# A change to a kernel

A Trainium2 kernel in Tile. Each change is traced through the code before it is run; then its result is given, and at the end why.

## The inputs

From the reference program:

~~~python
D_MODEL = 1024
BATCH = 1
SEQ = 256
DEPTH = 1
D_RNN = 1024
RNN_BLOCKS = 16
RNN_BW = D_RNN // RNN_BLOCKS
CONV_W = 4
LRU_C = 8.0
N_HEADS = 16
N_KV = 4
HEAD_DIM = 64
GROUP = N_HEADS // N_KV
WINDOW = 128
BLOCK_Q = 128
Q_DIM = N_HEADS * HEAD_DIM
KV_DIM = N_KV * HEAD_DIM
N_EXPERTS = 32
TOP_K = 4
D_FF = 1024
SWIGLU_LIMIT = 7.0
SWIGLU_ALPHA = 1.702
MOE_BLOCK = 128
EPS = 1e-6
SPLITS = (D_RNN, D_RNN, Q_DIM, KV_DIM, KV_DIM, D_MODEL, D_MODEL)
D_IN = sum(SPLITS)
kernel_name = "hybrid_rglru_swa_sink_moe_block"
_drawn_inputs = setup_inputs
def setup_inputs(seed: int = 0) -> dict:
    key = jax.random.key(seed)
    ks = jax.random.split(key, 24)
    f32 = jnp.float32
    L = DEPTH
    def nrm(k, shape, scale):
        return jax.random.normal(k, shape, f32) * scale
    def gain(k, shape):
        return 1.0 + 0.05 * jax.random.normal(k, shape, f32)
    u = jax.random.uniform(ks[12], (L, D_RNN), f32, 0.9, 0.999)
    sig = u ** (1.0 / LRU_C)
    rg_lambda = jnp.log(sig) - jnp.log1p(-sig)
    return {
        "x": nrm(ks[0], (BATCH, SEQ, D_MODEL), 1.0),
        "c": nrm(ks[1], (BATCH, D_MODEL), 1.0),
        "w_ada": nrm(ks[2], (L, D_MODEL, 6 * D_MODEL), 0.5 * D_MODEL ** -0.5),
        "b_ada": nrm(ks[3], (L, 6 * D_MODEL), 0.02),
        "norm_pre_mix": gain(ks[4], (L, D_MODEL)),
        "norm_post_mix": gain(ks[5], (L, D_MODEL)),
        "norm_pre_ffn": gain(ks[6], (L, D_MODEL)),
        "norm_post_ffn": gain(ks[7], (L, D_MODEL)),
        "w_in": nrm(ks[8], (L, D_MODEL, D_IN), D_MODEL ** -0.5),
        "b_in": nrm(ks[9], (L, D_IN), 0.02),
        "conv_w": nrm(ks[10], (L, CONV_W, D_RNN), CONV_W ** -0.5),
        "conv_b": nrm(ks[11], (L, D_RNN), 0.02),
        "rg_w_a": nrm(ks[13], (L, RNN_BLOCKS, RNN_BW, RNN_BW), RNN_BW ** -0.5),
        "rg_b_a": nrm(ks[14], (L, D_RNN), 0.02),
        "rg_w_x": nrm(ks[15], (L, RNN_BLOCKS, RNN_BW, RNN_BW), RNN_BW ** -0.5),
        "rg_b_x": nrm(ks[16], (L, D_RNN), 0.02),
        "rg_lambda": rg_lambda,
        "attn_sinks": nrm(ks[17], (L, N_HEADS), 0.5),
        "w_o_rnn": nrm(ks[18], (L, D_RNN, D_MODEL), D_RNN ** -0.5),
        "w_o_attn": nrm(ks[19], (L, Q_DIM, D_MODEL), Q_DIM ** -0.5),
        "w_out": nrm(ks[20], (L, D_MODEL, D_MODEL), D_MODEL ** -0.5),
        "router_w": nrm(ks[21], (L, D_MODEL, N_EXPERTS), D_MODEL ** -0.5),
        "router_b": nrm(ks[22], (L, N_EXPERTS), 0.01),
        "moe_w1": nrm(jax.random.fold_in(ks[23], 0), (L, N_EXPERTS, D_MODEL, 2 * D_FF), D_MODEL ** -0.5),
        "moe_b1": nrm(jax.random.fold_in(ks[23], 1), (L, N_EXPERTS, 2 * D_FF), 0.02),
        "moe_w2": nrm(jax.random.fold_in(ks[23], 2), (L, N_EXPERTS, D_FF, D_MODEL), D_FF ** -0.5),
        "moe_b2": nrm(jax.random.fold_in(ks[23], 3), (L, N_EXPERTS, D_MODEL), 0.02),
    }
def setup_inputs(seed=0):
    import zlib
    import numpy as np
    out = dict(_drawn_inputs(seed))
    spreads = {}
    factors = {'norm_post_ffn': 4.123,
     'rg_b_a': 8.0,
     'rg_b_x': 8.0,
     'attn_sinks': 4.331,
     'router_b': 3.359,
     'moe_b1': 8.0,
     'moe_b2': 8.0}
    for name, (base, spread) in spreads.items():
        noise = np.random.default_rng([zlib.crc32(name.encode()), seed]).standard_normal(out[name].shape)
        drawn = base * np.exp(spread * noise) if base else spread * noise
        out[name] = __import__('jax').numpy.asarray(drawn.astype(out[name].dtype))
    for name, factor in factors.items():
        out[name] = (out[name] * factor).astype(out[name].dtype)
    return out
~~~

## The kernel

This version passes the check below. Parts that the changes do not touch are left out, as marked.

~~~python
import math
from contextlib import ExitStack
import concourse.bass as bass
import concourse.tile as tile
from concourse import mybir
from concourse._compat import with_exitstack
F32 = mybir.dt.float32
F32R = mybir.dt.float32r
I32 = mybir.dt.int32
AF = mybir.ActivationFunctionType
OP = mybir.AluOpType
AX = mybir.AxisListType
ENG = mybir.EngineType
P = 128
D = 1024
S = 256
KC = D // P
# ... lines 18 to 31 stand in the diff
BIG = 3.0e38
VEC = {}
_o = 0
for _n, _w in (("b_ada", 48), ("n_pre_mix", 8), ("n_post_mix", 8), ("n_pre_ffn", 8), ("n_post_ffn", 8),
               ("b_xr", 8), ("b_gr", 8), ("b_q", 8), ("b_k", 2), ("b_ga_r", 8), ("b_ga_a", 8),
               ("cw0", 8), ("cw1", 8), ("cw2", 8), ("cw3", 8), ("cb", 8), ("rba", 8), ("rbx", 8), ("lam", 8)):
    VEC[_n] = (_o, _w)
    _o += _w
NVEC = _o
ROWS = {"v": (0, 256), "sink": (256, 16), "rb": (272, 32)}
NROW = 304
@with_exitstack
def tile_hybrid_block(ctx: ExitStack, tc: tile.TileContext, x_in, c, vecs, rows, w_ada, w_g1, w_qk, w_v, w_gate,
                      w_bd, w_or, w_oa, w_o, w_router, w1, b1, w2, b2, out):
    nc = tc.nc
    consts = ctx.enter_context(tc.tile_pool(name="consts", bufs=1))
    big = ctx.enter_context(tc.tile_pool(name="big", bufs=1))
    ring = ctx.enter_context(tc.tile_pool(name="ring", bufs=RING))
    sm = ctx.enter_context(tc.tile_pool(name="sm", bufs=2))
    psum = ctx.enter_context(tc.tile_pool(name="psum", bufs=1, space=bass.MemoryType.PSUM))
    before_experts = ExitStack()
    tmp = before_experts.enter_context(tc.tile_pool(name="tmp", bufs=5))
    ctx.enter_context(tc.manual_schedule())
    def wtile(src, shape, queue=nc.sync):
        t = ring.tile([P] + list(shape), F32, name="w", tag="w")
        queue.dma_start(out=t, in_=src)
        return t
    def rtile(shape, name):
        return ring.tile([P] + list(shape), F32, name=name, tag="w")
    def t2(shape=(512,), parts=P, name="t2"):
        return tmp.tile([parts] + list(shape), F32, name=name, tag="t2")
    def bank(tag, shape=(512,), parts=P):
        return psum.tile([parts] + list(shape), F32, name="bank_" + tag, tag=tag, bufs={"p": 3, "a": 5}[tag])
    x = big.tile([P, 2, D], F32, name="x", tag="x")
    cs = rtile((2, D), "cs")
    cb, sc_ = cs[:, 0], cs[:, 1]
    nc.sync.dma_start(out=cb, in_=bass.AP(tensor=c.tensor, offset=c.offset, ap=[[0, P], [1, D]]))
    for t in range(2):
        nc.sync.dma_start(out=x[:, t], in_=x_in[:, t])
    wada = [ring.tile([P, 2, D], F32, name="w", tag="w")]
    for n in range(2):
        nc.sync.dma_start(out=wada[0][:, n], in_=w_ada[0, :, n])
    vec = tmp.tile([P, NVEC], F32, name="vec", bufs=1)
    nc.scalar.dma_start(out=vec, in_=vecs)
    def v(name, j=None):
        o, w = VEC[name]
        return vec[:, o:o + w] if j is None else vec[:, o + j:o + j + 1]
    small = consts.tile([P, 8], F32, name="small")
# ... lines 80 to 83 left out
    b = bank("p")
    for _ in range(WARM):
        nc.tensor.matmul(b, zero[:, :P], zero, start=True, stop=True)
    diff = t2((P,), name="diff")
    nc.gpsimd.iota(diff, pattern=[[1, P]], base=0, channel_multiplier=-1, allow_small_or_imprecise_dtypes=True)
    ident = consts.tile([P, P], F32, name="ident")
    nc.vector.tensor_scalar(ident, diff, 0.0, None, op0=OP.is_equal)
    iota = consts.tile([P, S], F32, name="iota")
    nc.gpsimd.iota(iota, pattern=[[1, S]], base=0, channel_multiplier=0, allow_small_or_imprecise_dtypes=True)
    nd = t2((P + S,), name="nd")
    nd0, nd1 = nd[:, :P], nd[:, P:]
    nc.gpsimd.iota(nd0, pattern=[[1, P]], base=0, channel_multiplier=-1, allow_small_or_imprecise_dtypes=True)
    nc.gpsimd.affine_select(out=nd0, in_=nd0, pattern=[[-1, P]], compare_op=OP.is_ge, fill=NEG, base=0,
                            channel_multiplier=1)
    nc.gpsimd.iota(nd1, pattern=[[1, S]], base=-P, channel_multiplier=-1, allow_small_or_imprecise_dtypes=True)
    nc.gpsimd.affine_select(out=nd1, in_=nd1, pattern=[[-1, S]], compare_op=OP.is_ge, fill=NEG, base=P,
                            channel_multiplier=1)
    nc.gpsimd.affine_select(out=nd1, in_=nd1, pattern=[[1, S]], compare_op=OP.is_ge, fill=NEG, base=-1,
                            channel_multiplier=-1)
# ... lines 103 to 109 left out
    nc.vector.scalar_tensor_tensor(junk[:, 1], x[:, 1], 1.0, x[:, 1], op0=OP.mult, op1=OP.mult,
                                   accum_out=ssq[:, 1:2])
    def ada_dot(wt, n, j):
        nc.vector.scalar_tensor_tensor(wt[:, n], wt[:, n], 1.0, sc_, op0=OP.mult, op1=OP.mult,
                                       accum_out=ada[:, j:j + 1])
    rt = sm.tile([P, 2], F32, name="rs")
    nc.scalar.activation(rt, ssq, AF.Sqrt, bias=eps, scale=1.0 / D)
# ... lines 117 to 133 left out
    o_, _ = VEC["b_ada"]
# ... lines 135 to 139 left out
    def split(w, pool=True, mid=lambda: None):
        hi, lo = [ring.tile([P, 2 * D], F32R, name=n_, tag="w") for n_ in ("hi", "lo")]
# ... lines 142 to 177 left out
    for k in range(KC):
# ... lines 179 to 184 left out
        wt = rtile((2048,), "w")
# ... lines 186 to 194 left out
        if k < PLAIN:
            for f in range(16):
                nc.tensor.matmul(g1(f), wt[:, f * P:(f + 1) * P], hT[k], start=k == 0 and f % 2 == 0, stop=False,
                                 skip_group_check=True)
# ... lines 199 to 214 left out
    def mm_pair(w, z, mid, late=False):
        b = bank("p", (2, S))
        turns = [(n, i, k) for n in range(2) for i in range(3) for k in range(KC)]
        if late:
            turns.sort(key=lambda t: t[2])
        for j, (n, i, k) in enumerate(turns):
# ... lines 221 to 223 left out
            nc.tensor.matmul(b[:, n], w[n][m][:, k * P:(k + 1) * P], z[l][:, k],
                             start=k == 0 and i == 0 and (n == 0 or not late), stop=k == KC - 1 and i == 2,
                             skip_group_check=True)
# ... lines 227 to 245 left out
    def ev_gate(i, b):
        if i % 4 == 0:
            mgate[i // 4] = big.tile([P, KC, S], F32, name="mgate", tag="A" if i >= 4 else "sgr")
        for n in range(2):
            f = 2 * (i % 4) + n
            nc.scalar.activation(mgate[i // 4][:, f], b[:, n], AF.Tanh, scale=0.5,
                                 bias=v("b_ga_r" if i >= 4 else "b_ga_a", f))
# ... lines 253 to 274 left out
    def rnn_mm(u):
        xc = xcs[u]
        ba, bx = bank("a", (2, S)), bank("a", (2, S))
        for n in range(2):
            f = 2 * u + n
            for i, b in enumerate((ba, bx)):
                for h in range(2):
                    hs = slice(h * 64, (h + 1) * 64)
                    nc.tensor.matmul(b[hs, n], wbd[hs, i, f], xc[hs, n], start=True, stop=True)
        return ba, bx
    def rnn_gates(u, bb):
        _, r_, i_, a_ = unit(u)
# ... lines 287 to 299 left out
        nc.scalar.activation(z, z, AF.Sigmoid, scale=2.0 * math.sqrt(2.0 / math.pi))
# ... lines 301 to 334 left out
    def att_mm(pr, st):
        blk, gs = STEPS[st]
        n = P * (blk + 1)
        bb = [bank("a", (len(gs), n)) for _ in range(2)]
        for i, g in enumerate(gs):
            for half in range(2):
                hs = slice(half * 64, (half + 1) * 64)
# ... lines 342 to 368 left out
    def att_exp(pr, half):
        if half == 0:
            nc.scalar.activation(ess[pr], ess[pr], AF.Exp)
        for blk, gs in STEPS:
            t = att_tile(pr, half, blk, gs[0])
            for i, g in enumerate(gs):
                h = half * 4 + g
                nc.scalar.activation(t[:, i], t[:, i], AF.Exp, bias=nms[pr][:, blk, h:h + 1],
                                     accum_out=dens[pr][:, blk, h:h + 1])
# ... lines 378 to 399 left out
    def att_apply(pr, blk):
        o = bank("a", (4, P))
        for kb in range(blk + 1):
            for half in range(2):
                kv = pr * 2 + half
                nc.tensor.matmul(o[half * 64:(half + 1) * 64], vv[:, kb, kv * 64:(kv + 1) * 64], pTs[kb, half],
                                 start=kb == 0, stop=kb == blk)
        if not ya:
            ya.append(big.tile([P, KC, S], F32R, name="ya", tag="q"))
            ya.append(ring.tile([P, KC, S], F32R, name="ya", tag="w"))
        hi, lo = [t[:, pr * 4:pr * 4 + 4, blk * P:(blk + 1) * P] for t in ya]
        nc.scalar.activation(hi, o, AF.Copy)
        nc.vector.tensor_tensor(lo, o, hi, op=OP.subtract)
# ... lines 413 to 415 left out
    order = [(E // 2 + i) % E for i in range(E)]
    w_in_, whl, w1_first = {}, {}, []
    rest = [*range(8, 12), *range(16, 20), *range(12, 16), *range(20, 24)]
# ... lines 419 to 476 left out
    def merge_a(i, b):
        c_ = slice(2 * i, 2 * i + 2)
        nc.vector.scalar_tensor_tensor(mg[:, c_], mgate[0][:, c_], 1.0, b, op0=OP.add, op1=OP.mult)
    def merge_r(i, b):
        if not mgp:
            mgp.extend(big.tile([P, KC, S], F32R, name="mgp", tag=tag) for tag in ("sgr", "gr"))
        c_ = slice(2 * i, 2 * i + 2)
        t = t2((2, S))
        nc.vector.scalar_tensor_tensor(t, mgate[1][:, c_], 1.0, b, op0=OP.add, op1=OP.mult)
        nc.vector.tensor_tensor(mg[:, c_], mg[:, c_], t, op=OP.add)
        nc.scalar.activation(mgp[0][:, c_], mg[:, c_], AF.Copy)
        nc.vector.tensor_tensor(mgp[1][:, c_], mg[:, c_], mgp[0][:, c_], op=OP.subtract)
# ... lines 489 to 491 left out
    for i in range(22):
        if i == 14:
            mg = big.tile([P, KC, S], F32, name="mg", tag="h")
        mid, after = PLAN.get(i, ("", ""))
        step(i, evac[i], lambda: run(mid))
        if i == 0:
            for f in range(8):
                b_ = g1b[4 + f // 2][:, (f % 2) * S:(f % 2 + 1) * S]
                nc.vector.tensor_scalar(gr[:, f], b_, v("b_gr", f), None, op0=OP.add)
        run(after)
    nc.vector.tensor_tensor(ada[:, 16:48], ada[:, 16:48], vec[:, o_ + 16:o_ + 48], op=OP.add)
    gm, a2, gf, sh2 = ada[:, 16:24], ada[:, 32:40], ada[:, 40:48], ada[:, 24:32]
    nc.vector.tensor_tensor(gm, gm, v("n_post_mix"), op=OP.mult)
    nc.vector.scalar_tensor_tensor(a2, a2, 1.0, v("n_pre_ffn"), op0=OP.add, op1=OP.mult)
    nc.vector.tensor_tensor(gf, gf, v("n_post_ffn"), op=OP.mult)
    def spread(dst, col):
        for i in range(2):
            b = bank("p")
            for n in range(4):
                k = 4 * i + n
                nc.tensor.transpose(b[:, n * P:(n + 1) * P], col[:, k:k + 1].to_broadcast([P, P]), ident)
            nc.scalar.activation(dst(i), b, AF.Copy)
    rws = big.tile([P, 2, D], F32, name="rws", tag="h")
    b2s = [big.tile([E, 512], F32, name="b2s", tag=tag) for tag in ("k", "v")]
    for i in range(2):
        nc.scalar.dma_start(out=b2s[i], in_=b2[:, i * 512:(i + 1) * 512])
    b1t, b1r = [t2() for _ in range(2)], consts.tile([P, 2, 512], F32R, name="b1r")
    for h in range(2):
        for i in range(2):
            nc.scalar.dma_start(out=b1t[h][64 * i:64 * i + 64], in_=b1[64 * h:64 * h + 64])
    sel = consts.tile([P, 64], F32R, name="sel")
    nc.vector.tensor_tensor(sel, ident[:, 0:64], ident[:, 64:128], op=OP.add)
    sel2 = consts.tile([64, E], F32R, name="sel2")
    nc.vector.tensor_tensor(sel2, ident[:64, 0:E], ident[:64, E:2 * E], op=OP.add)
    slot = consts.tile([P, 2], F32, name="slot")
    nc.gpsimd.iota(slot[:, 0:1], pattern=[[0, 1]], base=0, channel_multiplier=1, allow_small_or_imprecise_dtypes=True)
    nc.vector.tensor_scalar(slot[:, 1:2], slot[:, 0:1], float(CAP), -float(CAP), op0=OP.is_ge, op1=OP.mult)
    nc.vector.tensor_tensor(slot[:, 0:1], slot[:, 0:1], slot[:, 1:2], op=OP.add)
    for h in range(2):
        nc.scalar.activation(b1r[:, h], b1t[h], AF.Copy)
        nc.vector.tensor_tensor(b1r[64:, h], b1t[h][64:], b1r[64:, h], op=OP.subtract)
    counts_ = t2((2, P), name="before")
    before, ones = counts_[:, 0], counts_[:, 1]
    nc.gpsimd.iota(before, pattern=[[1, P]], base=0, channel_multiplier=-1, allow_small_or_imprecise_dtypes=True)
    nc.vector.tensor_scalar(before, before, 0.0, None, op0=OP.is_gt)
    nc.vector.memset(ones, 1.0)
    ht = rtile((2, D), "ht")
    h2T = big.tile([P, 2, KC, P], F32, name="h2T", tag="A")
    lg = consts.tile([P, 2, E + 4], F32, name="lg")
    nc.gpsimd.memset(lg[:, :, E:], -BIG)
    top = consts.tile([P, 2, 8], F32, name="top")
    mk = consts.tile([P, 2, E + 4], F32, name="mk")
    gate = consts.tile([P, 2, E], F32, name="gate")
    gslot = consts.tile([P, 4], F32, name="gslot")
# ... lines 546 to 552 stand in the diff
    def w_out(t, ks):
        for h in range(2):
            for k in ks:
                w = whl[22 + k // 2][k % 2]
                mm3(mixb[t, h], [m_[:, k, t * P:(t + 1) * P] for m_ in mgp], [w_[:, halves(h)] for w_ in w], k == 0,
                    k == KC - 1)
    def square(src, t, i):
        j = t2()
        nc.scalar.activation(j, src, AF.Square, accum_out=sums[:, t, i:i + 1])
    def first_half(t, i, e=EPS):
        part = sm.tile([P, 1], F32, name="part")
        nc.vector.tensor_scalar(part, sums[:, t, i:i + 1], 1.0 / D, e, op0=OP.mult, op1=OP.add)
        return part
    def rstd2(t, i, part=None):
        part = first_half(t, i) if part is None else part
        r = sm.tile([P, 1], F32, name="rs2")
        nc.scalar.activation(r, sums[:, t, i + 1:i + 2], AF.Sqrt, bias=part, scale=1.0 / D)
        nc.vector.reciprocal(r, r)
        return r
    def residual(t, mid=lambda: None):
        m = [t2() for _ in range(2)]
        for h in range(2):
            square(mixb[t, h], t, h)
            nc.vector.tensor_tensor(m[h], mixb[t, h], rws[:, 0, halves(h)], op=OP.mult)
            if h == 0:
                part = first_half(t, 0, 4 * EPS)
        r = rstd2(t, 0, part)
        mid()
        for h in range(2):
            s = halves(h)
            nc.vector.scalar_tensor_tensor(x[:, t, s], m[h], r, x[:, t, s], op0=OP.mult, op1=OP.add)
            square(x[:, t, s], t, 2 + h)
        for h in range(2):
            s = halves(h)
# ... lines 587 to 590 left out
    def norm2(t, part, mid=lambda: None):
        mid()
        r = rstd2(t, 2, part)
        nc.vector.tensor_scalar(ht[:, t, halves(0)], ht[:, t, halves(0)], r, None, op0=OP.mult)
        nc.scalar.activation(ht[:, t, halves(1)], ht[:, t, halves(1)], AF.Copy, scale=r)
    def turn_h2(t):
        for h in range(2):
            b = bank("p", (4, P))
            for n in range(4):
                nc.tensor.transpose(b[:, n], ht[:, t, (4 * h + n) * P:(4 * h + n + 1) * P], ident)
            if h == 0:
                nc.vector.tensor_copy(h2T[:, t, 0:4], b)
            else:
                nc.scalar.activation(h2T[:, t, 4:8], b, AF.Copy)
    def shifts():
        b = bank("p", (E,))
        for k in range(KC):
            nc.tensor.matmul(b, sh2[:, k:k + 1].to_broadcast([P, P]), rw[:, k], start=k == 0, stop=k == KC - 1)
        nc.vector.tensor_tensor(row[:, 272:304], row[:, 272:304], b, op=OP.add)
    def logits(t):
        lb = bank("p", (E,))
# ... lines 612 to 614 left out
    def choose(t, lb):
        nc.vector.tensor_tensor(lg[:, t, :E], lb, row[:, 272:304], op=OP.add)
        nc.vector.max(out=top[:, t], in_=lg[:, t, :E])
        nc.vector.memset(top[:, t, 4:8], -BIG)
        nc.vector.match_replace(out=mk[:, t], in_to_replace=top[:, t], in_values=lg[:, t], imm_value=BIG)
# ... lines 620 to 627 left out
    def weigh():
# ... lines 629 to 631 left out
        for t in range(2):
            nc.vector.scalar_tensor_tensor(gate[:, t], gate[:, t], 1.0, mask[:, t], op0=OP.mult, op1=OP.mult,
                                           accum_out=den_g[:, t:t + 1])
# ... lines 635 to 638 left out
    hts = []
    def split_tokens():
        hth = big.tile([P, 2, D], F32R, name="hth", tag="q")
        htl = ring.tile([P, 2, D], F32R, name="htl", tag="w")
        for t in range(2):
            nc.scalar.activation(hth[:, t], ht[:, t], AF.Copy)
            nc.gpsimd.tensor_tensor(htl[:, t], ht[:, t], hth[:, t], op=OP.subtract)
        hts.extend((hth, htl))
    def slots(b, t, out):
        nc.vector.tensor_tensor(out, iota[:, None, 0:CAP].to_broadcast([P, 4, CAP]),
                                pos[:, t, 4 * b:4 * b + 4, None].to_broadcast([P, 4, CAP]), op=OP.is_equal)
    def gather(b, i, ts=range(2), ps=None):
        if b not in xgs:
            pms = t3("pm", (2, 4, CAP), F32R)
            for t in range(2):
                slots(b, t, pms[:, t])
            xgs[b] = (big.tile([P, KC, 4, CAP], F32, name="xg", tag="A" if b % 2 else "gr"), pms)
        xg, pms = xgs[b]
        if ps is None:
            ps = bank("p", (2, 4 * CAP))
        for n in range(2):
            f = 2 * i + n
            parts = hts or [ht]
            for t in ts:
                for j, z in enumerate(parts):
                    nc.tensor.matmul(ps[:, n], z[:, t, f * P:(f + 1) * P], pms[:, t].rearrange("p a b -> p (a b)"),
                                     start=t == 0 and n == 0 if len(ts) == 1 else t == 0 and j == 0,
                                     stop=t == 1 and j == len(parts) - 1, skip_group_check=len(ts) == 1)
        if ts[-1] == 1:
            for n in range(2):
                f = 2 * i + n
                nc.scalar.activation(xg[:, f].rearrange("p e s -> p (e s)"), ps[:, n], AF.Identity, bias=sh2[:, f:f + 1])
        return ps
    for i in range(22, 26):
# ... lines 673 to 676 left out
        if i == 22:
            shifts()
            spread(lambda i: rws[:, 0, halves(i)], gm)
        if i == 23:
            spread(lambda i: rws[:, 1, halves(i)], a2)
            nc.scalar.activation(warm, eps, AF.Sqrt)
    def keep_warm(n):
        for _ in range(n):
            nc.tensor.matmul(warm_b, ident, rws[:, 0, halves(0)], start=True, stop=True)
    b0 = order[0] // 4
    pm0 = t2((2, 4, CAP))
    w_out(0, range(4, 8))
    part = residual(0)
    norm2(0, part)
    w_out(1, range(4, 8))
    part = residual(1, lambda: turn_h2(0))
    warm_b = bank("a")
    keep_warm(KW[0])
    lb = logits(0)
    keep_warm(KW[1])
    norm2(1, part, lambda: choose(0, lb))
    number(0)
    slots(b0, 0, pm0[:, 0])
    xgs[b0] = (None, pm0)
    turn_h2(1)
    keep_warm(KW[2])
    lb = logits(1)
    pss = [gather(b0, i, (0,), bank("a", (2, 4 * CAP))) for i in range(2)]
    choose(1, lb)
    number(1)
    pss += [gather(b0, i, (0,), bank("a", (2, 4 * CAP))) for i in range(2, 4)]
# ... lines 708 to 775 stand in the diff
    def turned(li):
        n = li.shape[-1] // P
        ps = bank("p", (n, P))
        for j in range(n):
            nc.tensor.transpose(ps[:, j], li[:, j * P:(j + 1) * P], ident)
# ... lines 781 to 834 stand in the diff
        for i, z in enumerate((pos, gate)):
            for t in range(2):
                z2 = t3("gl", (2, E))
                nc.vector.tensor_copy(z2, z[:, t, None, :].to_broadcast([P, 2, E]))
                nc.tensor.transpose(ps[:, i, t * P:(t + 1) * P], z2.rearrange("p a b -> p (a b)"), ident)
        gT = t3("pm", (S,))
        nc.vector.tensor_copy(gT[:E], ps[:E, 1])
        nc.scalar.activation(bt, ps, AF.Copy)
# ... lines 843 to 855 stand in the diff
    def bias2(gT):
        for t in range(2):
            for h in range(2):
# ... lines 859 to 870 stand in the diff
            if k < KC - len(spaces):
                ts.append(wtile(w1[e, k], (2 * D,)))
            else:
                t = big.tile([P, 2 * D], F32, name="w", tag=spaces[k - KC])
                nc.sync.dma_start(out=t, in_=w1[e, k])
                ts.append(t)
        return ts
    def w2_load(e):
        ts = [wtile(w2[e, k], (2, D)) for k in range(3 if e == order[-1] else 4)]
        if e == order[-1]:
            ts.append(rtile((2, D), "w"))
# ... lines 882 to 955 stand in the diff
        if n == E - 2:
            turn(act[e], aT_p)
        combine(G, ys, ts=(0,))
# ... lines 959 to 997 stand in the diff
    def combine_last(G, ys, stop):
        for i, t, h in ((0, 0, 0), (0, 0, 1), (0, 1, 0), (1, 0, 0), (1, 0, 1), (0, 1, 1), (1, 1, 0), (1, 1, 1)):
# ... lines 1000 to 1009 stand in the diff
    def out_gain(t, h):
        nc.vector.tensor_tensor(os[:, t, h], fb[t, h], gfr[:, h], op=OP.mult)
    def out_add(t, h, r, vector=True):
        o = os[:, t, h]
        if vector:
            nc.vector.scalar_tensor_tensor(o, o, r, x[:, t, halves(h)], op0=OP.mult, op1=OP.add)
        else:
            nc.scalar.activation(o, o, AF.Copy, scale=r)
            nc.gpsimd.tensor_tensor(o, o, x[:, t, halves(h)], op=OP.add)
        (nc.sync if vector else nc.scalar).dma_start(out=out[t * P:(t + 1) * P, halves(h)], in_=o)
    out_square(0, 0)
    out_gain(0, 1)
    out_square(0, 1)
    out_gain(0, 0)
    part = first_half(0, 0)
    out_square(1, 0)
    out_gain(1, 1)
    r0 = rstd2(0, 0, part)
    part = first_half(1, 0)
    out_square(1, 1)
    out_gain(1, 0)
    out_add(0, 0, r0)
    r1_ = rstd2(1, 0, part)
    out_add(0, 1, r0, False)
    out_add(1, 0, r1_)
    out_add(1, 1, r1_)
def kernel(**inputs):
# ... lines 1037 to 1048 left out
    cut = np.cumsum([0, D, D, D, 256, 256, D, D])
# ... lines 1050 to 1052 left out
    def pairs(w):
        n = w.shape[1] // 256
        return w.reshape(KC, P, n, 2, P).transpose(2, 1, 3, 0, 4)
    ada_order = [j for k in range(8) for j in (k, 8 + k)] + list(range(16, 48))
    w_ada = a["w_ada"].T.reshape(48, P, D)[ada_order].reshape(24, 2, P, D).transpose(0, 2, 1, 3)
    vecs = np.concatenate([cols(z) for z in (
        a["b_ada"], a["norm_pre_mix"], a["norm_post_mix"], a["norm_pre_ffn"], a["norm_post_ffn"],
        bi[0], bi[1], bi[2], bi[3], bi[5], bi[6], a["conv_w"][0], a["conv_w"][1], a["conv_w"][2], a["conv_w"][3],
        a["conv_b"], a["rg_b_a"], a["rg_b_x"], a["rg_lambda"])], axis=1)
    rows = np.concatenate([bi[4], a["attn_sinks"], a["router_b"]])[None]
    bd = np.stack([a[n].reshape(KC, 2, 64, 64).transpose(1, 2, 0, 3).reshape(P, KC, 64)
                   for n in ("rg_w_a", "rg_w_x")], axis=1).reshape(P, D)
    apart = lambda z: np.concatenate([z[..., 0::2], z[..., 1::2]], axis=-1)
    arrays = {
        "x": a["x"].reshape(2, P, D).transpose(1, 0, 2),
# ... lines 1068 to 1071 left out
        "w_g1": np.concatenate([wi[0], wi[1]], axis=1).reshape(KC, P, 2048),
        "w_qk": np.concatenate([pairs(wi[3]), pairs(wi[2])], axis=0),
        "w_v": wi[4].reshape(KC, P, S).transpose(1, 0, 2),
        "w_gate": np.concatenate([pairs(wi[6]), pairs(wi[5])], axis=0),
# ... lines 1076 to 1087 left out
    args = [nc.dram_tensor(k, z.shape, F32, kind="ExternalInput").ap() for k, z in arrays.items()]
    args.append(nc.dram_tensor("out_0_dram", (S, D), F32, kind="ExternalOutput").ap())
# ... lines 1090 to 1093 left out
~~~

## The check

Each version is built for the chip and then run in the instruction-level simulator with its race detector on. The run must end, and the outputs must be finite and agree with the reference within bounds. A version can fail by a data race, a semaphore race, a deadlock, NaN or inf, wrong values, a read of memory that it has not written, or a refusal by the build. The simulator fills memory that was never written with NaN and refuses most reads of bytes that still belong to an earlier tile. Tile gives a tile its slot at its first write; tiles of one tag take their slots in the order in which the code first writes them, while other ready work may be reordered; a deadlock over slots is found when the kernel is built.

## Change 1, to the kernel above

~~~diff
--- before.py
+++ after.py
@@ -18,14 +18,13 @@
 NH = 16
 E = 32
 CAP = 64
-ROUNDS = ((0, CAP), (64, 32), (96, 64), (160, 64), (224, 32))
+JOBS = 15
 EPS = 1e-6
 LIMIT = 7.0
 ALPHA = 1.702
 RING = 18
 WARM = 5
 KW = (2, 2, 1)
-AGAIN = 6
 NEG = -1.0e30
 PLAN = {0: ('', 'g0 s1'), 1: ('', 'h0 c1 s0 c0'), 2: ('A', 'g1 m1 A'), 3: ('R1 A M00 m0', 'h1 A R0 X00'), 4: ('d1 M01', 's3 X01'), 5: ('d0 M02', 'X02 E00 D0 A M10 A'), 6: ('', 'M11 N00 X10 M12'), 7: ('E01 s2 X11 N01', 'X12 T000 A'), 8: ('P00 T010', 'E10 c2 A T011'), 9: ('P01 m2', 'N10 c3 E11'), 10: ('', 'N11 D1 g3 q0 q1 S0 T100'), 11: ('P10 A T110', 'R2 T111 g2 m3'), 12: ('R3 P11', 'h2 A'), 13: ('S1', 'h3 d2 D2 d3 D3 A'), 14: ('', 'q2 S2 q3 y0 S3'), 15: ('A y2', ''), 16: ('y1', 'A'), 17: ('', 'A y3'), 19: ('', 'A A')}
 ISSUE = {-1: 'wwaww', 0: 'aw', 2: 'w', 5: 'a', 8: 'aw', 11: 'w', 14: 'aa', 19: 'aw', 21: 'w', 22: 'aw', 28: 'w', 29: 'w', 31: 'w', 33: 'a', 36: 'aa', 37: 'aw', 42: 'w', 43: 'wawwa', 49: 'w', 50: 'w', 52: 'awa', 54: 'w', 60: 'w', 64: 'e', 69: 'ww', 71: 'e', 72: 'e', 74: 'e', 76: 'eee'}
@@ -546,7 +545,6 @@
     mask = consts.tile([P, 2, E], F32, name="mask")
     pos = consts.tile([P, 2, E], F32, name="pos")
     sums = consts.tile([P, 2, 4], F32, name="sums")
-    cnt = consts.tile([1, E], I32, name="cnt")
     mixb = {(t, h): bank("a") for t in range(2) for h in range(2)}
     def halves(h):
         return slice(h * 512, (h + 1) * 512)
@@ -708,68 +706,66 @@
     slots(b0, 1, pm0[:, 1])
     xgs[b0] = (big.tile([P, KC, 4, CAP], F32, name="xg", tag="A" if b0 % 2 else "gr"), pm0)
     gather(b0, 0, (1,), pss[0])
-    nb = bank("p", (E,), 1)
+    nb = bank("p", (E,))
     for t in range(2):
-        nc.tensor.matmul(nb, ones[:, 0:1], mask[:, t], start=t == 0, stop=t == 1)
+        nc.tensor.matmul(nb, ones, mask[:, t], start=t == 0, stop=t == 1)
+    cnt = consts.tile([P, E], F32, name="cnt")
     nc.vector.tensor_copy(cnt, nb)
-    at_end = sorted(order[:AGAIN] + order[-2:])
-    assert at_end == list(range(at_end[0], at_end[0] + AGAIN + 2))
-    most = consts.tile([1, 1], I32, name="most")
-    nc.vector.tensor_reduce(most, cnt[:, at_end[0]:at_end[-1] + 1], axis=AX.X, op=OP.max)
+    jobs = consts.tile([P, 16], F32, name="jobs")
+    job_e, job_4e, job_s = [consts.tile([P, 16], F32, name=n_) for n_ in ("job_e", "job_4e", "job_s")]
+    job_i = consts.tile([1, 2, 16], I32, name="job_i")
+    def list_jobs():
+        v, n = t3("gl", (3, E)), 3 * E
+        flat = v.rearrange("p a b -> p (a b)")
+        rank = t3("ys", (n,))
+        nc.vector.tensor_scalar(rank, iota[:, :n], -1.0, float(n), op0=OP.mult, op1=OP.add)
+        for r in range(3):
+            nc.vector.tensor_scalar(v[:, r], cnt, float(CAP * (r + 1)), None, op0=OP.is_gt)
+        nc.vector.tensor_tensor(flat, flat, rank, op=OP.mult)
+        nc.vector.max(out=jobs[:, 0:8], in_=flat)
+        nc.vector.match_replace(out=rank, in_to_replace=jobs[:, 0:8], in_values=flat, imm_value=0.0)
+        nc.vector.max(out=jobs[:, 8:16], in_=rank)
+        nc.vector.tensor_scalar(job_e, jobs, -1.0, float(n), op0=OP.mult, op1=OP.add)
+        nc.vector.tensor_scalar(job_s, job_e, float(E), None, op0=OP.is_ge)
+        nc.vector.tensor_scalar(job_4e, job_e, float(2 * E), None, op0=OP.is_ge)
+        nc.vector.tensor_tensor(job_s, job_s, job_4e, op=OP.add)
+        nc.vector.scalar_tensor_tensor(job_e, job_s, -float(E), job_e, op0=OP.mult, op1=OP.add)
+        nc.vector.tensor_scalar(job_e, job_e, float(E - 1), None, op0=OP.min)
+        nc.vector.tensor_scalar(job_s, job_s, 1.0, float(CAP), op0=OP.add, op1=OP.mult)
+        nc.vector.tensor_scalar(job_4e, job_e, 4.0, None, op0=OP.mult)
+        nc.vector.tensor_copy(job_i[:, 0], jobs[0:1])
+        nc.vector.tensor_copy(job_i[:, 1], job_e[0:1])
     before_experts.close()
     tmp2 = ctx.enter_context(tc.tile_pool(name="tmp2", bufs=1))
     def t3(tag, shape=(512,), dtype=F32):
         return tmp2.tile([P] + list(shape), dtype, name=tag, tag=tag, bufs=1)
-    def shape(r):
-        s0, w = ROUNDS[r]
-        return s0, w, P // w, D // (P // w)
-    def gather1(e, r):
-        s0, w = ROUNDS[r]
-        pms = t3("gl", (2, w), F32R)
-        for t in range(2):
-            nc.vector.tensor_scalar(pms[:, t], iota[:, s0:s0 + w], pos[:, t, e:e + 1], None, op0=OP.is_equal)
-        ps = bank("p", (KC, w))
-        turns = [(f, t, z) for f in range(KC) for t in range(2) for z in hts]
-        for i, (f, t, z) in enumerate(turns):
-            nc.tensor.matmul(ps[:, f], z[:, t, f * P:(f + 1) * P], pms[:, t], start=i == 0, stop=i == len(turns) - 1,
-                             skip_group_check=True)
-        xg = t3("aT", (KC, w))
-        nc.vector.tensor_tensor(xg, ps, sh2[:, :, None].to_broadcast([P, KC, w]), op=OP.add)
-        return xg
     picks = {}
     def pick(e):
         picks[e] = tmp2.tile([P, 2, 2, CAP], F32R, name="pick", tag="pick", bufs=2)
         nc.gpsimd.tensor_copy(picks[e].rearrange("p a b s -> p (a b) s"),
                               sel[:, 4 * e % 64:4 * e % 64 + 4, None].to_broadcast([P, 4, CAP]))
-    def first(e, xk, w1t, ks=range(KC), bb=None, r=0):
-        _, w, q_, n_ = shape(r)
+    def first(xk, w1t, bias, ks=range(KC), bb=None):
         bb = bb or (bank("a"), bank("a"))
-        if r == 0 and e not in picks:
-            pick(e)
         for k in ks:
             if k == KC - 1:
                 for i, o in enumerate(bb):
-                    c0, rows_ = (4 * e + 2 * i) % 64, b1r[:, e // 16]
-                    if r == 0:
-                        nc.tensor.matmul(o, picks[e][:, i].rearrange("p a b -> p (a b)"), rows_, start=False, stop=False)
-                        continue
-                    for q in range(q_):
-                        nc.tensor.matmul(o[q * w:(q + 1) * w, :n_],
-                                         sel[:, c0 + q * n_ // 512:c0 + q * n_ // 512 + 1].bitcast(F32).to_broadcast([P, w]),
-                                         rows_[:, q * n_ % 512:q * n_ % 512 + n_].bitcast(F32), start=False, stop=False)
+                    hs = bias(i)
+                    for j, (m, z) in enumerate(hs):
+                        nc.tensor.matmul(o, m.rearrange("p a b -> p (a b)"), z, start=False, stop=False)
             for i, o in enumerate(bb):
-                for q in range(q_):
-                    c0 = i * D + q * n_
-                    nc.tensor.matmul(o[q * w:(q + 1) * w, :n_], xk(k), w1t[k][:, c0:c0 + n_], start=k == 0,
+                for q in range(2):
+                    c0 = i * D + q * 512
+                    nc.tensor.matmul(o[q * CAP:(q + 1) * CAP], xk(k), w1t[k][:, c0:c0 + 512], start=k == 0,
                                      stop=k == KC - 1)
         return bb
-    def swiglu(bb, r=0):
-        n_ = shape(r)[3]
-        g, l = [b[:, :n_] for b in bb]
-        gl, s, li = t3("gl", (n_,)), t3("ys", (n_,)), t3("aT" if r else "li", (n_,))
-        nc.vector.tensor_scalar(gl, g, LIMIT, None, op0=OP.min)
+    def bias1(e):
+        pick(e)
+        return lambda i: [(picks[e][:, i], b1r[:, e // 16])]
+    def swiglu(bb):
+        gl, s, li = t3("gl"), t3("ys"), t3("li")
+        nc.vector.tensor_scalar(gl, bb[0], LIMIT, None, op0=OP.min)
         nc.scalar.activation(s, gl, AF.Sigmoid, scale=ALPHA)
-        nc.vector.tensor_scalar(li, l, LIMIT, -LIMIT, op0=OP.min, op1=OP.max)
+        nc.vector.tensor_scalar(li, bb[1], LIMIT, -LIMIT, op0=OP.min, op1=OP.max)
         nc.vector.scalar_tensor_tensor(li, li, 1.0, gl, op0=OP.add, op1=OP.mult)
         nc.vector.tensor_tensor(li, li, s, op=OP.mult)
         return li
@@ -781,54 +777,28 @@
         return ps
     def turn(li, aT):
         nc.scalar.activation(aT, turned(li), AF.Copy)
-    def marks(e, r):
-        s0, w, q_, _ = shape(r)
-        pg = t3("gl", (2, q_, w))
-        for t in range(2):
-            nc.vector.tensor_scalar(pg[:, t], iota[:, None, s0:s0 + w].to_broadcast([P, q_, w]), pos[:, t, e:e + 1], None,
-                                    op0=OP.is_equal)
-        return pg
-    def spots(e, pg, i=1, G=None):
-        ps = bank("p", (S + 1,))
-        for t in range(2):
-            nc.tensor.transpose(ps[:, t * P:(t + 1) * P], pg[:, t].rearrange("p a b -> p (a b)"), ident)
-        for t in range(2):
-            nc.tensor.matmul(ps[:, S:], pg[:, t].rearrange("p a b -> p (a b)"), gate[:, t, e:e + 1], start=t == 0,
-                             stop=t == 1)
-        if G is None:
-            G = tmp2.tile([P, S], F32R, name="G", tag="G1", bufs=1)
-        g = gslot[:, i:i + 1]
-        nc.scalar.activation(G, ps[:, :S], AF.Copy)
-        nc.scalar.activation(g, ps[:, S:], AF.Copy)
-        return G, g
-    def second(aT, w2t, G, ks=range(KC), y=None, r=0, raw=False):
-        _, w, q_, n_ = shape(r)
+    def second(aT, w2t, ks=range(KC), y=None):
         y = y or bank("a")
-        j_ = n_ // P
         for k in ks:
-            lhs = aT[:, k % j_, k // j_ * w:(k // j_ + 1) * w]
-            for q in range(q_):
-                nc.tensor.matmul(y[q * w:(q + 1) * w, :n_], lhs, w2t[k // 2][:, k % 2, q * n_:(q + 1) * n_],
-                                 start=k == 0, stop=k == KC - 1)
-        return y if ks[-1] < KC - 1 or raw else second_out(y, G, r)
-    def second_out(y, G, r=0):
-        n_ = shape(r)[3]
-        hi, lo = [tmp2.tile([P, n_], F32R, name="ys", tag=tag, bufs=1) for tag in ("ys", "gl")]
-        nc.scalar.activation(hi, y[:, :n_], AF.Copy, scale=G[1])
-        nc.vector.scalar_tensor_tensor(lo, y[:, :n_], G[1], hi, op0=OP.mult, op1=OP.subtract)
+            for q in range(2):
+                nc.tensor.matmul(y[q * CAP:(q + 1) * CAP], aT[:, k % 4, k // 4 * CAP:(k // 4 + 1) * CAP],
+                                 w2t[k // 2][:, k % 2, q * 512:(q + 1) * 512], start=k == 0, stop=k == KC - 1)
+        return y
+    def gated(y, G):
+        hi, lo = [tmp2.tile([P, 512], F32R, name="ys", tag=tag, bufs=1) for tag in ("ys", "gl")]
+        nc.scalar.activation(hi, y, AF.Copy, scale=G[1])
+        nc.vector.scalar_tensor_tensor(lo, y, G[1], hi, op0=OP.mult, op1=OP.subtract)
         return hi, lo
-    def combine(G, ys, r=0, ts=range(2)):
-        _, w, q_, n_ = shape(r)
+    def combine(G, ys, ts=range(2)):
         for t in ts:
-            for q0 in range(0, q_, 2):
-                b = {q: bank("p", (n_,)) for q in (q0, q0 + 1)}
-                for i in (1, 0):
-                    for q in b:
-                        qs = slice(q * w, (q + 1) * w)
-                        nc.tensor.matmul(b[q], G[0][qs, t * P:(t + 1) * P], ys[i][qs], start=i == 1, stop=i == 0)
-                for q in b:
-                    d = ff[:, t, q * n_:(q + 1) * n_]
-                    nc.vector.tensor_tensor(d, d, b[q], op=OP.add)
+            b = [bank("p") for _ in range(2)]
+            for i in (1, 0):
+                for q in range(2):
+                    qs = slice(q * CAP, (q + 1) * CAP)
+                    nc.tensor.matmul(b[q], G[0][qs, t * P:(t + 1) * P], ys[i][qs], start=i == 1, stop=i == 0)
+            for q in range(2):
+                d = ff[:, t, halves(q)]
+                nc.vector.tensor_tensor(d, d, b[q], op=OP.add)
     bt = consts.tile([64, 2, S], F32R, name="bt")
     def rows_turned():
         ps = bank("p", (2, S), 64)
@@ -843,13 +813,16 @@
         nc.vector.tensor_tensor(bt[E:, 1], ps[E:, 1], bt[E:, 1], op=OP.subtract)
         nc.vector.tensor_scalar(bt[E:, 0], ps[E:, 0], 0.0, None, op0=OP.mult)
         return gT
-    def spots0(e, i=0, G=None):
+    def spots0(row_of, i=0, G=None, first_slot=None):
         ps = bank("p", (2, S))
-        nc.tensor.matmul(ps, sel2[:, e:e + 1].to_broadcast([64, P]), bt, start=True, stop=True)
+        nc.tensor.matmul(ps, row_of.to_broadcast([64, P]), bt, start=True, stop=True)
         if G is None:
             G = tmp2.tile([P, S], F32R, name="G", tag="G", bufs=1)
         g = gslot[:, i:i + 1]
-        nc.vector.tensor_scalar(G, ps[:, 0], slot[:, 0:1], None, op0=OP.is_equal)
+        if first_slot is None:
+            nc.vector.tensor_scalar(G, ps[:, 0], slot[:, 0:1], None, op0=OP.is_equal)
+        else:
+            nc.vector.tensor_scalar(G, ps[:, 0], first_slot, slot[:, 0:1], op0=OP.subtract, op1=OP.is_equal)
         nc.vector.scalar_tensor_tensor(t3("pg", (S,)), G, 1.0, ps[:, 1], op0=OP.mult, op1=OP.mult,
                                        accum_out=g)
         return G, g
@@ -859,12 +832,6 @@
                 b = bank("p")
                 nc.tensor.matmul(b, gT[:E, t * P:(t + 1) * P], b2s[h], start=True, stop=True)
                 nc.scalar.activation(ff[:, t, halves(h)], b, AF.Copy)
-    engines = [ENG.PE, ENG.Activation, ENG.DVE]
-    def more(n, r, body):
-        with tc.If(n > ROUNDS[r][0]):
-            body(r)
-            if r + 1 < len(ROUNDS):
-                more(n, r + 1, body)
     def w1_load(e, spaces=()):
         ts = w1_first if e == order[0] else []
         for k in range(len(ts), KC):
@@ -882,74 +849,51 @@
             for i in range(2):
                 nc.sync.dma_start(out=ts[3][:, i], in_=w2[e, 3, :, i])
         return ts
-    def first_more(e, r, w1t):
-        if r == 1 and not shared:
-            spare[:] = [bank("a"), bank("a")]
-        x1 = gather1(e, r)
-        first(e, lambda k: x1[:, k], w1t, bb=spare, r=r)
-        turn(swiglu(spare, r), held[e % 2, r])
-    def second_more(e, r, w2t):
-        G = spots(e, marks(e, r), 1)
-        combine(G, second(held[e % 2, r], w2t, G, y=shared[0] if shared else None, r=r), r)
-    held, act, num, w1ts, w2ts, spare, shared = {}, {}, {}, {}, {}, [], []
+    act, w1ts, w2ts = {}, {}, {}
     e = order[0]
     w1ts[e] = w1_load(e)
     bb = None
     xk = lambda e: lambda k: xgs[e // 4][0][:, k, e % 4]
     gather(b0, 1, (1,), pss[1])
-    bb = first(e, xk(e), w1ts[e], range(0, 2))
+    b1_ = bias1(e)
+    bb = first(xk(e), w1ts[e], b1_, range(0, 2))
     gather(b0, 2, (1,), pss[2])
-    bb = first(e, xk(e), w1ts[e], range(2, 4), bb)
+    bb = first(xk(e), w1ts[e], b1_, range(2, 4), bb)
     gather(b0, 3, (1,), pss[3])
-    bb = first(e, xk(e), w1ts[e], range(4, 8), bb)
+    bb = first(xk(e), w1ts[e], b1_, range(4, 8), bb)
     weigh()
     act[e] = swiglu(bb)
-    def note(e):
-        num[e] = nc.values_load(cnt[:, e:e + 1], engines=engines, min_val=0, max_val=S,
-                                skip_runtime_bounds_check_because="a count of the tokens")
     rest = lambda: None
     for n in range(1, E - 1):
         p_, e = order[n - 1], order[n]
         if n == 1:
             gT = rows_turned()
             split_tokens()
+            list_jobs()
         w1ts[e] = w1_load(e, ("sgr", "h", "A") if n == 1 else ())
+        b1_ = bias1(e)
+        bb = first(xk(e), w1ts[e], b1_, range(0, 1))
+        rest()
         if n == E - 2:
-            bb = first(e, xk(e), w1ts[e], range(0, 1))
-            rest()
-            bb = first(e, xk(e), w1ts[e], range(1, 4), bb)
+            bb = first(xk(e), w1ts[e], b1_, range(1, 4), bb)
             tail = rtile((2048,), "tail")
             gfr = tail[:, :D].rearrange("p (a b) -> p a b", a=2)
             spread(lambda i: gfr[:, i], gf)
             Gt = tmp2.tile([P, 2, S], F32R, name="G", tag="pm", bufs=1)
-            Gs = [spots0(f, 2 + i, Gt[:, i]) for i, f in enumerate(order[-2:])]
+            Gs = [spots0(sel2[:, f:f + 1], 2 + i, Gt[:, i]) for i, f in enumerate(order[-2:])]
             aT_p = tail[:, D:D + 512].rearrange("p (a b) -> p a b", a=4)
-            bb = first(e, xk(e), w1ts[e], range(4, 8), bb)
+            bb = first(xk(e), w1ts[e], b1_, range(4, 8), bb)
         else:
-            bb = first(e, xk(e), w1ts[e], range(0, 1))
-            rest()
-            bb = first(e, xk(e), w1ts[e], range(1, 8), bb)
-        if n >= AGAIN:
-            note(e)
-            more(num[e], 1, lambda r: first_more(e, r, w1ts[e]))
+            bb = first(xk(e), w1ts[e], b1_, range(1, 8), bb)
         w2ts[p_] = w2_load(p_)
         aT = t3("aT", (4, P))
         turn(act[p_], aT)
-        G = spots0(p_)
+        G = spots0(sel2[:, p_:p_ + 1])
         act[e] = swiglu(bb)
         if n == 1:
             ff = big.tile([P, 2, D], F32, name="ff", tag="h")
             bias2(gT)
-            halls = [big.tile([P, 4, P], F32, name="held", tag=tag) for tag in "kv"]
-            hall = big.tile([P, 4, 4, P], F32, name="held", tag="sgr")
-            halls += [hall[:, i] for i in range(4)]
-            for i in range(2):
-                held.update({(i, 2): halls[i], (i, 3): halls[2 + i], (i, 1): halls[4 + i][:, 0:2],
-                             (i, 4): halls[4 + i][:, 2:4]})
-        y = second(aT, w2ts[p_], G, raw=True)
-        if n > AGAIN:
-            more(num[p_], 1, lambda r: second_more(p_, r, w2ts[p_]))
-        ys = second_out(y, G)
+        ys = gated(second(aT, w2ts[p_]), G)
         if n < E - 4:
             for i in (0, 1) if n == 1 else (n % 4,):
                 gather(order[n - n % 4 + 4] // 4, i)
@@ -959,39 +903,66 @@
         rest = lambda G=G, ys=ys: combine(G, ys, ts=(1,))
     p_, e = order[-2:]
     w1ts[e], w2ts[p_], w2ts[e] = w1_load(e), w2_load(p_), w2_load(e)
-    bb = first(e, xk(e), w1ts[e], range(0, 1))
+    b1_ = bias1(e)
+    bb = first(xk(e), w1ts[e], b1_, range(0, 1))
     rest()
-    bb = first(e, xk(e), w1ts[e], range(1, 8), bb)
-    every = engines + [ENG.SP]
-    some = nc.values_load(most, engines=every, min_val=0, max_val=S,
-                          skip_runtime_bounds_check_because="a count of the tokens")
-    with tc.If(some > CAP):
-        spare[:] = [bank("a"), bank("a")]
-        shared.append(bank("a"))
-        note(e)
-        more(num[e], 1, lambda r: first_more(e, r, w1ts[e]))
-        more(num[p_], 1, lambda r: second_more(p_, r, w2ts[p_]))
-        more(num[e], 1, lambda r: second_more(e, r, w2ts[e]))
-        flat = w1ts[e]
-        wt = [w.rearrange("p (a b) -> p a b", a=2) for w in flat[:4]]
-        for f in order[:AGAIN]:
-            again = nc.values_load(cnt[:, f:f + 1], engines=every, min_val=0, max_val=S,
-                                   skip_runtime_bounds_check_because="a count of the tokens")
-            with tc.If(again > CAP):
-                for k in range(KC):
-                    nc.scalar.dma_start(out=flat[k], in_=w1[f, k])
-                first_more(f, 1, flat)
-                more(again, 2, lambda r: first_more(f, r, flat))
-                for k in range(4):
-                    nc.scalar.dma_start(out=wt[k], in_=w2[f, k])
-                second_more(f, 1, wt)
-                more(again, 2, lambda r: second_more(f, r, wt))
+    bb = first(xk(e), w1ts[e], b1_, range(1, 8), bb)
+    working = [ENG.PE, ENG.Activation, ENG.DVE, ENG.SP]
+    for_bias = consts.tile([P, 8], F32, name="for_bias")
+    nc.gpsimd.iota(for_bias, pattern=[[CAP, 2], [-1, 4]], base=0, channel_multiplier=1,
+                   allow_small_or_imprecise_dtypes=True)
+    high = consts.tile([P, 2], F32, name="high")
+    nc.gpsimd.iota(high[:, 0:1], pattern=[[0, 1]], base=0, channel_multiplier=1, allow_small_or_imprecise_dtypes=True)
+    nc.vector.tensor_scalar(high[:, 1:2], high[:, 0:1], float(CAP), -float(CAP), op0=OP.is_ge, op1=OP.mult)
+    nc.vector.tensor_scalar(for_bias, for_bias, high[:, 1:2], None, op0=OP.add)
+    nc.vector.tensor_scalar(high[:, 1:2], high[:, 0:1], float(E), -float(E), op0=OP.is_ge, op1=OP.mult)
+    nc.vector.tensor_tensor(high[:, 0:1], high[:, 0:1], high[:, 1:2], op=OP.add)
+    def job(j):
+        e = nc.values_load(job_i[:, 1, j:j + 1], engines=[ENG.SP], min_val=0, max_val=E - 1,
+                           skip_runtime_bounds_check_because="limited to the last expert")
+        w1t = [wtile(w1[bass.ds(e, 1), k].rearrange("o p f -> (o p) f"), (2 * D,)) for k in range(KC)]
+        w2t = [wtile(w2[bass.ds(e, 1), k].rearrange("o p a f -> (o p) a f"), (2, D)) for k in range(4)]
+        eq, at = t3("pg", (E,)), sm.tile([P, 2], F32, name="at")
+        nc.vector.tensor_scalar(eq, iota[:, :E], job_e[:, j:j + 1], None, op0=OP.is_equal)
+        for t in range(2):
+            nc.vector.scalar_tensor_tensor(t3("li", (E,)), eq, 1.0, pos[:, t], op0=OP.mult, op1=OP.mult,
+                                           accum_out=at[:, t:t + 1])
+        nc.vector.tensor_scalar(at, at, job_s[:, j:j + 1], None, op0=OP.subtract)
+        pms = t3("gl", (2, CAP), F32R)
+        for t in range(2):
+            nc.vector.tensor_scalar(pms[:, t], iota[:, :CAP], at[:, t:t + 1], None, op0=OP.is_equal)
+        ps = bank("p", (KC, CAP))
+        turns = [(f, t, z) for f in range(KC) for t in range(2) for z in hts]
+        for i, (f, t, z) in enumerate(turns):
+            nc.tensor.matmul(ps[:, f], z[:, t, f * P:(f + 1) * P], pms[:, t], start=i == 0, stop=i == len(turns) - 1,
+                             skip_group_check=True)
+        xg = t3("aT", (KC, CAP))
+        nc.vector.tensor_tensor(xg, ps, sh2[:, :, None].to_broadcast([P, KC, CAP]), op=OP.add)
+        row_of = sm.tile([64, 1], F32R, name="row_of")
+        nc.vector.tensor_scalar(row_of, high[:64, 0:1], job_e[:64, j:j + 1], None, op0=OP.is_equal)
+        picked = t3("gl", (8, CAP), F32R)
+        nc.vector.tensor_scalar(picked, for_bias[:, :, None].to_broadcast([P, 8, CAP]), job_4e[:, j:j + 1], None,
+                                op0=OP.is_equal)
+        bias = lambda i: [(picked[:, 4 * h + 2 * i:4 * h + 2 * i + 2], b1r[:, h]) for h in range(2)]
+        li = swiglu(first(lambda k: xg[:, k], w1t, bias))
+        aT = t3("aT", (4, P))
+        turn(li, aT)
+        G = spots0(row_of, first_slot=job_s[:, j:j + 1])
+        combine(G, gated(second(aT, w2t), G))
+    def do_jobs(j):
+        left = nc.values_load(job_i[:, 0, j:j + 1], engines=working, min_val=0, max_val=3 * E,
+                              skip_runtime_bounds_check_because="the rank of a pair")
+        with tc.If(left > 0):
+            job(j)
+            if j + 1 < JOBS:
+                do_jobs(j + 1)
+    do_jobs(0)
     act[e] = swiglu(bb)
     nc.scalar.activation(warm, eps, AF.Sqrt)
-    y = second(aT_p, w2ts[p_], Gs[0], range(0, 2), bank("p"))
+    y = second(aT_p, w2ts[p_], range(0, 2), bank("p"))
     aT_e = t3("aT", (4, P))
     turn(act[e], aT_e)
-    y = second(aT_p, w2ts[p_], Gs[0], range(2, 4), y)
+    y = second(aT_p, w2ts[p_], range(2, 4), y)
     fb = {(t, h): bank("a") for t in range(2) for h in range(2)}
     for (t, h), b in fb.items():
         nc.tensor.matmul(b, ident, ff[:, t, halves(h)], start=True, stop=False, skip_group_check=True)
@@ -1000,10 +971,10 @@
             qs = slice(h * CAP, (h + 1) * CAP)
             nc.tensor.matmul(fb[t, h], G[0][qs, t * P:(t + 1) * P], ys[i][qs], start=False, stop=stop and i == 1,
                              skip_group_check=True)
-    ys = second(aT_p, w2ts[p_], Gs[0], range(4, 8), y)
-    y = second(aT_e, w2ts[e], Gs[1], range(0, 2), bank("p"))
+    ys = gated(second(aT_p, w2ts[p_], range(4, 8), y), Gs[0])
+    y = second(aT_e, w2ts[e], range(0, 2), bank("p"))
     combine_last(Gs[0], ys, False)
-    combine_last(Gs[1], second(aT_e, w2ts[e], Gs[1], range(2, 8), y), True)
+    combine_last(Gs[1], gated(second(aT_e, w2ts[e], range(2, 8), y), Gs[1]), True)
     os, junk = [rtile((2, 2, 512), n_) for n_ in ("os", "junk")]
     def out_square(t, h):
         nc.scalar.activation(junk[:, t, h], fb[t, h], AF.Square, accum_out=sums[:, t, h:h + 1])
~~~

### Trace

1. The hunks, in order.
- Constants: `ROUNDS` and `AGAIN` go, `JOBS = 15` comes.
- The `[1, E]` I32 `cnt` is removed.
- `nb` becomes 128 partitions of tag "p". `cnt` becomes `[P, E]` F32. New consts: `jobs`, `job_e`, `job_4e`, `job_s`, `job_i`. New `list_jobs` uses tags "gl" and "ys". `first`, `bias1` and `swiglu` lose the round argument.
- `marks` and `spots` go. `second` returns the bank, `gated` replaces `second_out`, and `combine` is fixed to two halves.
- `spots0` takes `row_of` and `first_slot`.
- `more` is removed.
- The expert loop loses its `If` blocks and the `held` tiles (tags "k", "v", "sgr").
- The tail gains `for_bias`, `high`, `job` and nested `do_jobs`, which use ring tag "w", tags "pg", "li", "gl", "aT", "ys", "G" and banks "a" and "p".
- The last `second` calls are wrapped in `gated`.

2. Is `ones` alive at the `nb` matmul? It is `counts_[:, 1]`, written by `nc.vector.memset(ones, 1.0)`, and the matmul precedes `before_experts.close()`. The stationary operand is [128,128] and the output [128,32], so every partition of `cnt` holds the counts.

3. `list_jobs`, run at n == 1.
- `t3` is defined by the time of the call. `rank` = 96 − i for i in 0..95, and `iota` has 256 columns.
- `flat` is written in three slices of 32 before the product reads it.
- `match_replace` writes `rank` from `flat`, after the last read of the first contents.
- An empty entry has `jobs` = 0, so the index is 96, `job_s` = 2, and the expert is 96 − 64 = 32, clamped to 31. That fits `max_val=E - 1`.
- The tags have one buffer each. "gl" and "ys" from `swiglu` and `rows_turned` have only earlier readers.
- There are 1024 assignments. Jobs total the sum of ceil(cnt/64) − 1, which is below 1024/64 = 16, so 15 jobs suffice.

4. The main loop, tags "gl" and "ys".
- Trip n writes `ys` (hi in "ys", lo in "gl"), then `combine(ts=(0,))`, and `rest()` in trip n+1 reads them again.
- The next "gl" and "ys" writes are in `swiglu(bb)`, after `rest()`.
- `list_jobs` runs before any `ys` exists.
- `bias1(e)` picks into a two-buffer tag whose earlier tile was read at k = 7 of an earlier `first`, so slot order holds.

5. `for_bias` and `picked`.
- Column c = 4h + j holds p + 64h − j, then minus 64 for p ≥ 64. It equals 4e when (p mod 64) + 64h = 4e + j, the row that `sel[:, 4e % 64 + j]` picks from `b1r[:, e // 16]`.
- Is there a false match in the other h? For h = 1 and e = 15, 4e = 60. The value is at least 64 − 3 = 61, so there is none. For h = 0 and e = 16 it needs (p mod 64) = 64 + j, which cannot occur.
- `high[:64, 0]` is p mod 32, matching `sel2`.
- `picked` is [P, 8, 64], and each slice of two gives a 128-column stationary operand.

6. Ring slots at `do_jobs(0)`. `RING = 18`, and every `wtile` and `rtile` has tag "w". Here p_ = order[30] and e = order[31]. Ring tiles read inside or after the `If`:
- `w2ts[p_]`: 4 tiles, read by `second(aT_p, w2ts[p_], ...)` after the block.
- `w2ts[e]`: 3 `wtile` plus 1 `rtile`, so 4 tiles, read after the block.
- `tail`: 1 tile, holding `gfr` and `aT_p`, read after the block.
- `htl`: 1 tile, read inside `job` through `hts`.

That is 10 slots. `w1ts[e]` (8 tiles) has its last reader in `first(xk(e), ..., range(1, 8), bb)`, before the block, so those 8 slots can free. 10 + 8 = 18 agrees with `RING`, and explains why the old code reloaded into `flat = w1ts[e]` instead of allocating.

7. `job(0)` writes 12 new ring tiles: `w1t` 0..7, then `w2t` 0..3.
- The first 8 take the freed slots.
- `w2t[0]` needs a ninth slot. It can come from `w1t[0]` once `first` has read it at k = 0.
- Does `first` wait on anything behind the stalled DMA? The `w2t` loads sit on the sync queue after all `w1t` loads. The gather, `picked` and `first` need only vector work, `hts` and `w1t`. No cycle forms in job 0, provided a tile's slot is freed inside the block once its readers finish.
- The printed lines do not show how the builder treats a release within an `If`. The old code allocated and reused "p" banks and "gl" tiles inside `first_more`, with the same write-then-read order as here.

8. Nested jobs.
- `job(1)` is inside the `If` of job 0 and writes 12 more tiles, after job 0's were all read by `first` and `second`.
- With 8 rotating slots, `w1t` 0..3 take the slots job 0's `w1t` 4..7 held, and 4..7 wait for job 0's `second`. That matmul precedes them in code.
- `htl` stays live to job 14, and the count of 10 is unchanged on every trip.

9. PSUM in the block.
- Tag "a" has 5 banks. `bb` of expert e holds 2 across the block, because `swiglu(bb)` follows it.
- A job's `first` takes 2 and `second` takes 1, for 5 in total. The pair frees after the job's `swiglu`, and `y` frees after `gated`.
- Tag "p" has 3 banks: gather `ps`, `turned`, `spots0`, then two per t in `combine`, each read before the third later request.
- The gather has `start` only at i = 0, and later columns meet cleared bits and overwrite. The Trainium skill, "PSUM — Partial Sum Buffer", gives this idiom for disjoint columns.

10. Single-buffer tags across the block.
- "li" holds `act[p_]`, read by `turn(act[e], aT_p)` at n = 30, so it is free.
- "G" was last read by `rest()` before the block.
- `Gs` lives in "pm" and `gslot` columns 2 and 3, while the job writes column 0.
- "aT": `xg` is read by `first`, and then `aT` is written.
- "gl" order in a job: `pms`, then `picked`, then `gl`, then lo. `picked` waits for the gather matmuls, and `gl` follows the k = 7 bias matmuls that read `picked`. Each predecessor's readers come earlier in code.
- `at` is written per column by `accum_out` before its subtraction.

11. Values and operands.
- `G` = (pos − first_slot == slot). `bt[:, 0]` is float32r, and positions up to 255 are small integers.
- `row_of` is F32R like `sel2`, and a vector instruction writes it.
- The DMAs with `bass.ds(e, 1)` issue from sync, the only engine that loads `e`. SP is in `working`, and no gpsimd work is in the block.
- The lines that fix `pos` for unselected tokens are left out.

12. Weighing. No fault follows from the printed lines. The riskiest new access is the ring allocation inside the nested `If`: 12 tiles per job against 8 free slots. It is closed by `first(lambda k: xg[:, k], w1t, bias)`, which frees `w1t` slots before `second` needs `w2t`. A slot deadlock at build remains possible if such releases do not count within the block, and a refusal of the register-indexed DMA ranks after it. A pass is forecast with moderate confidence.

Verdict before the run: it passes the check (chance of passing: 60 in 100).

### Result

The version deadlocked.

~~~text
DeadlockException: Deadlock detected!
Tile w_7104 (needed by I-7100, BassTileConditionalBlock from kernel.py::955) is waiting for a slot of tag 'w' (without tag= or offset=, a tile's tag is its name) of pool 'ring' (bufs=18); only 10 of that tag's slots are held (by htl_3011, tail_6901, w_7023, w_7025, w_7027, w_7029, w_7031, w_7033, w_7035, w_7037), but this control-flow block can't start until as many are free as its body uses.
If the tiles on a line above must be live at the same time, raise bufs= for their tag or give some of them another tag.
  line 1061, in kernel: with tile.TileContext(nc) as tc:
~~~

## Trying a fix

Tile w_7104 belongs to the conditional block I-7100. Tag 'w' has 18 slots, of which 10 are held: htl, tail and eight tiles w_7023 to w_7037, the count of `w2ts[p_]` and `w2ts[e]`. Eight remain, yet a single `job` already writes 8 tiles for `w1t` and 4 for `w2t`, so more than eight are wanted. Step 12 saw 12 against 8 and relied on releases inside the body; the block must have its slots before it starts, so no read by `first` can supply them. The two `wtile` lines in `job` set this off. One repair fits the weights into eight slots: loading into the finished tiles of `w1ts[order[-1]]` asks for none inside the block, and `w2` must follow `first`, whose weights it overwrites.

~~~diff
--- before.py
+++ after.py
@@ -921,6 +921,8 @@
         e = nc.values_load(job_i[:, 1, j:j + 1], engines=[ENG.SP], min_val=0, max_val=E - 1,
                            skip_runtime_bounds_check_because="limited to the last expert")
-        w1t = [wtile(w1[bass.ds(e, 1), k].rearrange("o p f -> (o p) f"), (2 * D,)) for k in range(KC)]
-        w2t = [wtile(w2[bass.ds(e, 1), k].rearrange("o p a f -> (o p) a f"), (2, D)) for k in range(4)]
+        w1t = w1ts[order[-1]]
+        w2t = [w.rearrange("p (a b) -> p a b", a=2) for w in w1t[:4]]
+        for k in range(KC):
+            nc.sync.dma_start(out=w1t[k], in_=w1[bass.ds(e, 1), k].rearrange("o p f -> (o p) f"))
         eq, at = t3("pg", (E,)), sm.tile([P, 2], F32, name="at")
         nc.vector.tensor_scalar(eq, iota[:, :E], job_e[:, j:j + 1], None, op0=OP.is_equal)
@@ -946,4 +948,6 @@
         bias = lambda i: [(picked[:, 4 * h + 2 * i:4 * h + 2 * i + 2], b1r[:, h]) for h in range(2)]
         li = swiglu(first(lambda k: xg[:, k], w1t, bias))
+        for k in range(4):
+            nc.sync.dma_start(out=w2t[k], in_=w2[bass.ds(e, 1), k].rearrange("o p a f -> (o p) a f"))
         aT = t3("aT", (4, P))
         turn(li, aT)
~~~

The body now takes no slot of 'w': the eight tiles of `w1ts[order[-1]]` and the 10 held ones make 18, all written before the block, and `os` and `junk` come after it. Each reload follows its readers in code, so Tile orders the overwrites. Banks of "a" stand at 2 held plus at most 3. What could still show is a hidden limit of the 15 nested blocks, such as registers, or another tag's count. A pass is likelier than not. Chance of passing: 73 in 100.

The patched version deadlocked.

~~~text
DeadlockException: Deadlock detected!
Tile bank_a_7162 (needed by I-7100, BassTileConditionalBlock from kernel.py::959) is waiting for a slot of tag 'a' of pool 'psum' (bufs=5); only 2 of that tag's slots are held (by bank_a_7042, bank_a_7043), but this control-flow block can't start until as many are free as its body uses.
If the tiles on a line above must be live at the same time, raise bufs= for their tag or give some of them another tag.
  line 1065, in kernel: with tile.TileContext(nc) as tc:
~~~

### A second try, on top of the first

The first fault is gone: the message no longer names tag 'w' but a second fault that it hid. Block I-7100 now waits for tag 'a': of 5 banks, bank_a_7042 and bank_a_7043 are held, likely the `bb` of the last expert, which `act[e] = swiglu(bb)` reads after the block. Three are free. One `job` writes two banks in `first` and one in `second`, so one level fits, but every nested level calls `bank("a")` anew, and the body as counted uses more than three. Steps 9 and 12 took the banks to come back within the block. The removed code wrote only `spare` and `shared`, three banks for all levels. The repair restores that: three banks taken once inside the outermost `If`, and passed to every job.

~~~diff
--- before.py
+++ after.py
@@ -947,5 +947,5 @@
                                 op0=OP.is_equal)
         bias = lambda i: [(picked[:, 4 * h + 2 * i:4 * h + 2 * i + 2], b1r[:, h]) for h in range(2)]
-        li = swiglu(first(lambda k: xg[:, k], w1t, bias))
+        li = swiglu(first(lambda k: xg[:, k], w1t, bias, bb=spare[:2]))
         for k in range(4):
             nc.sync.dma_start(out=w2t[k], in_=w2[bass.ds(e, 1), k].rearrange("o p a f -> (o p) a f"))
@@ -953,9 +953,12 @@
         turn(li, aT)
         G = spots0(row_of, first_slot=job_s[:, j:j + 1])
-        combine(G, gated(second(aT, w2t), G))
+        combine(G, gated(second(aT, w2t, y=spare[2]), G))
+    spare = []
     def do_jobs(j):
         left = nc.values_load(job_i[:, 0, j:j + 1], engines=working, min_val=0, max_val=3 * E,
                               skip_runtime_bounds_check_because="the rank of a pair")
         with tc.If(left > 0):
+            if j == 0:
+                spare.extend(bank("a") for _ in range(3))
             job(j)
             if j + 1 < JOBS:
~~~

Tag 'a' now needs 2 held banks plus 3 for all 15 levels, which is its 5. Each job's first matmuls start afresh, and Tile makes them wait for the earlier job's readers. The other tags of the body, "p", "gl", "li", "aT", "ys", "pg" and "G", have their readers before the block, so none should be held. Register pressure of 15 nested blocks and the values of the job lists remain unproven. A pass is likely. Chance of passing: 77 in 100.

The patched version passed the check.

The run confirms that both slot waits are gone; the patched version was not run on a chip. The patch cures the fault and keeps the jobs, but gives up loading `w2t` before `first` has read `w1t`. Three corrections: "Steps 9 and 12 took the banks": step 12 speaks of ring slots alone. "wrote only `spare` and `shared`" holds for the removed last block; earlier `more` blocks could ask for new banks. The list after "The other tags of the body" leaves out "at" and "row_of" of pool `sm`, which are first written inside the block and have no holder before it.

## Why change 1 failed

Where tiles of a tag that a control-flow block does not use stay live across it, as some of "w" and the two of "a" do here, the block waits at entry until as many of the tag's slots are free as its body first writes tiles; the messages put it as "as many are free as its body uses". Neither prints the body's count: of "w" it is more than 8, of "a" more than 3.

Before the change the last block wrote no new "w" tile: it reloaded `flat = w1ts[e]`, and it took `spare` and `shared` once for all its levels.

On a chip. The build stops while the instructions are being ordered, so no program exists and nothing reaches a chip.

The trace in hindsight. Step 6 was right on 10 held and 8 free. Step 7 went wrong: the ninth slot "can come from `w1t[0]` once `first` has read it at k = 0". It took rotation within the 8 free slots to be enough, under a condition that it stated. Slots are reused inside a body: each job of the patched version writes the one-buffer tag "gl" four times. But the old reuse of "p" and "gl", on which the step closed, concerns tags with no holder across the block, and says nothing of a tag with ten. Step 6 had the printed sign in `flat = w1ts[e]`.

Step 8 rests on the same rotation. Step 9 leans on it for tag "a", and the second run refuted it. Step 1 lists `bias1` among the functions that lose an argument, but `bias1` is new. Step 12 closed the risk on that rotation and ranked the deadlock only "possible". Its second suspicion, the register-indexed DMA, was unfounded: the patched version passes with `bass.ds(e, 1)` on sync.

To carry over. When a change first writes tiles of a pool tag inside a control-flow block, such as a `tc.If` body, while other tiles of that tag stay live across the block, some of them not used by it, subtract those live tiles from `bufs` and compare the remainder with the number of tiles that the body first writes, its nested blocks included. Where tiles of the tag that the block does not use stay live across it, do not count on a slot being freed mid-body when the body needs more than is free at entry; one cure is to write one set of tiles and let every level reuse it.
